# A change to a kernel

A Trainium2 kernel in Tile. Each change is traced through the code before it is run; then its result is given, and at the end why.

## The inputs

From the reference program:

~~~python
D_MODEL = 1024
BATCH = 1
SEQ = 512
DEPTH = 1
CONV_DIM = 512
CONV_WIDTH = 31
GLA_HEADS = 4
GLA_DK = 128
GLA_DV = 256
GLA_LOWRANK = 16
GLA_TAU = 16.0
GLA_CHUNK = 64
QK_DIM = GLA_HEADS * GLA_DK
V_DIM = GLA_HEADS * GLA_DV
N_BRANCH = 2
N_GROUPS = 4
EXPERTS_PER_GROUP = 8
N_EXPERTS = N_GROUPS * EXPERTS_PER_GROUP
TOP_K = 2
D_EXPERT = 512
EPS = 1e-6
N_MOD = 6
IN_SIZES = (2 * CONV_DIM, QK_DIM, QK_DIM, V_DIM, V_DIM, GLA_LOWRANK, N_BRANCH * D_MODEL)
IN_DIM = 2 * CONV_DIM + 2 * QK_DIM + 2 * V_DIM + GLA_LOWRANK + N_BRANCH * D_MODEL
kernel_name = "hybrid_conv_gla_hmoe_adaln_block"
_drawn_inputs = setup_inputs
def setup_inputs(seed: int = 0) -> dict:
    key = jax.random.key(seed)
    ks = jax.random.split(key, 32)
    f32 = jnp.float32
    L, D = DEPTH, D_MODEL
    def nrm(k, shape, scale):
        return jax.random.normal(k, shape, f32) * scale
    def gain(k, shape):
        return 1.0 + 0.05 * jax.random.normal(k, shape, f32)
    return {
        "x": jax.random.normal(ks[0], (BATCH, SEQ, D), f32),
        "c": jax.random.normal(ks[1], (BATCH, D), f32),
        "w_ada": nrm(ks[2], (L, D, N_MOD * D), 0.5 * D ** -0.5),
        "b_ada": nrm(ks[3], (L, N_MOD * D), 0.02),
        "g_norm1": gain(ks[4], (L, D)),
        "w_in": nrm(ks[5], (L, D, IN_DIM), D ** -0.5),
        "w_dw": nrm(ks[6], (L, CONV_WIDTH, 1, CONV_DIM), CONV_WIDTH ** -0.5),
        "b_dw": nrm(ks[7], (L, CONV_DIM), 0.02),
        "g_conv_ln": gain(ks[8], (L, CONV_DIM)),
        "b_conv_ln": nrm(ks[9], (L, CONV_DIM), 0.02),
        "w_conv_pw": nrm(ks[10], (L, CONV_DIM, D), CONV_DIM ** -0.5),
        "b_conv_pw": nrm(ks[11], (L, D), 0.02),
        "w_a2": nrm(ks[12], (L, GLA_LOWRANK, QK_DIM), GLA_LOWRANK ** -0.5),
        "b_a2": nrm(ks[13], (L, QK_DIM), 0.02),
        "g_gla_norm": gain(ks[14], (L, V_DIM)),
        "w_gla_o": nrm(ks[15], (L, V_DIM, D), V_DIM ** -0.5),
        "w_out": nrm(ks[16], (L, D, D), D ** -0.5),
        "g_norm2": gain(ks[17], (L, D)),
        "w_router_g": nrm(ks[18], (L, D, N_GROUPS), D ** -0.5),
        "b_router_g": nrm(ks[19], (L, N_GROUPS), 0.01),
        "w_router_e": nrm(ks[20], (L, D, N_EXPERTS), D ** -0.5),
        "b_router_e": nrm(ks[21], (L, N_EXPERTS), 0.01),
        "w1": nrm(ks[22], (L, N_EXPERTS, D, D_EXPERT), D ** -0.5),
        "w3": nrm(ks[23], (L, N_EXPERTS, D, D_EXPERT), D ** -0.5),
        "w2": nrm(ks[24], (L, N_EXPERTS, D_EXPERT, D), D_EXPERT ** -0.5),
        "w_ada_f": nrm(ks[25], (D, 2 * D), 0.5 * D ** -0.5),
        "b_ada_f": nrm(ks[26], (2 * D,), 0.02),
        "g_final": gain(ks[27], (D,)),
    }
def setup_inputs(seed=0):
    import zlib
    import numpy as np
    out = dict(_drawn_inputs(seed))
    spreads = {}
    factors = {'b_ada': 3.148,
     'g_norm1': 4.174,
     'b_dw': 8.0,
     'g_conv_ln': 6.823,
     'b_conv_ln': 23.778,
     'b_conv_pw': 23.677,
     'b_a2': 8.0,
     'g_gla_norm': 7.477,
     'g_norm2': 3.353,
     'b_router_g': 8.0,
     'b_router_e': 31.064}
    for name, (base, spread) in spreads.items():
        noise = np.random.default_rng([zlib.crc32(name.encode()), seed]).standard_normal(out[name].shape)
        drawn = base * np.exp(spread * noise) if base else spread * noise
        out[name] = __import__('jax').numpy.asarray(drawn.astype(out[name].dtype))
    for name, factor in factors.items():
        out[name] = (out[name] * factor).astype(out[name].dtype)
    return out
~~~

## The kernel

This version passes the check below. Parts that the changes do not touch are left out, as marked.

~~~python
from contextlib import ExitStack
import concourse.bass as bass
import concourse.tile as tile
from concourse import mybir
from concourse._compat import with_exitstack
from concourse.masks import make_identity
F32 = mybir.dt.float32
F32R = mybir.dt.float32r
BF16 = mybir.dt.bfloat16
I32 = mybir.dt.int32
U32 = mybir.dt.uint32
AF = mybir.ActivationFunctionType
ALU = mybir.AluOpType
PSUM = bass.MemoryType.PSUM
P = 128
S = 512
D = 1024
ND = D // P
NT = S // P
CONV = 512
NC = CONV // P
WID = 31
H = 4
DK = 128
DV = 256
RANK = 16
TAU = 16.0
NG = 4
EPG = 8
NE = NG * EPG
NR = NG + NE
NP = NE // 2
DE = 512
CAP = 64
EMPTY = 1024
EPS = 1e-6
QSCALE = DK ** -0.5
BIG = 3.0e38
OFF_Q = 2 * CONV
OFF_K = OFF_Q + H * DK
OFF_V = OFF_K + H * DK
OFF_R = OFF_V + H * DV
OFF_A1 = OFF_R + H * DV
OFF_G = OFF_A1 + RANK
CW = 256
LO_EVERY = 2
BEHIND = 150
WARM = 30, 5, 5
AHEAD = 1
NEXT = 3
DIRECT = {0: 0}
NW = 14
TAIL = [[(c, c + 256) for c in range(0, 1024, 256)], [(0, 256), (256, 512), (512, 640), (640, 768), (768, 896), (896, 1024)]]
@with_exitstack
def kernel_body(ctx: ExitStack, tc: tile.TileContext, a, dbg=None):
    nc = tc.nc
    V, A, G, T, SY = nc.vector, nc.scalar, nc.gpsimd, nc.tensor, nc.sync
    def tt(out, in0, in1, op):
        return V.tensor_tensor(out, in0, in1, op=op)
    def stt(out, in0, scalar, in1, op0, op1):
        return V.scalar_tensor_tensor(out, in0, scalar, in1, op0=op0, op1=op1)
    def split(src, hi, lo):
        A.copy(hi, src)
        tt(lo, src, hi.bitcast(F32), ALU.subtract)
    NOSYNC = mybir.DependencyInfo(mybir.DependencyClass.NoSync, mybir.DependencyReason.DATA)
    raw_ins = lambda ins: getattr(ins, "ins", ins)
    def after(ins, other):
        tc.add_manual_dep(raw_ins(ins), raw_ins(other).name, NOSYNC, reason="order")
    cp = ctx.enter_context(tc.tile_pool(name="cp", bufs=1))
    ps = ctx.enter_context(tc.tile_pool(name="ps", bufs=1, space=PSUM))
    ctx.enter_context(tc.manual_schedule(engines={mybir.EngineType.SP}))
    plo_stack, pa_stack = ExitStack(), ExitStack()
    plo = plo_stack.enter_context(tc.tile_pool(name="plo", bufs=1))
    pa = pa_stack.enter_context(tc.tile_pool(name="pa", bufs=1))
    LOW = {"raw": (4, D), "raw8": (2, 2 * D), "hi": (2, D), "lo": (3, D), "zy": (9, 512), "yc": (8, 512), "v": (4, D), "qk": (8, 512), "tmp": (4, 512), "acc": (2, D)}
    HIGH = {"sr": (4, D), "b": (4, 512), "dd": (2, 512), "mm": (2, 512), "attn": (2, 512),
            "eb": (1, 512), "kd": (1, 512), "kt": (1, 512)}
    def tl(tag, name, shape=None, dt=F32):
        n, w = LOW.get(tag) or HIGH[tag]
        return (plo if tag in LOW else pa).tile([P, w] if shape is None else list(shape), dt, tag=tag, bufs=n, name=name)
    for tag in 'acc yc raw8 zy v qk hi lo raw tmp'.split():
        tl(tag, "place_" + tag)
    def bank(tag, name):
        n = {"mm": 3, "bg": 1, "tr": 2, "g": 2}[tag]
        return ps.tile([P, 512], F32, tag=tag, bufs=n, name=name)
    rows0 = pa.tile([8, P], F32, tag="rows", bufs=4, name="rows0")
    rows1 = pa.tile([24, P], F32, tag="rows", bufs=4, name="rows1")
# ... lines 88 to 90 left out
    def load_x(t):
        xin[t] = tl("v", f"x{t}")
        SY.dma_start(xin[t], a["x"][0, t * P:(t + 1) * P, :])
    def load_ada(j):
        if j % 2 == 0 or j == ND - 1:
            whole = tl("raw8", f"adaw{j}", (P, ND, 2, P))
            adaw[j, 0], adaw[j, 1] = whole[:, 0:4], whole[:, 4:8]
        else:
            adaw[j, 0], adaw[j, 1] = (tl("raw", f"adaw{j}_{h}", (P, 4, 2, P)) for h in range(2))
        for h in range(2):
            for g in range(2):
                SY.dma_start(adaw[j, h][:, :, g, :], w_ada[:, 4 * h:4 * h + 4, g * D + j * P:g * D + (j + 1) * P])
    def load_w(j):
        wst[j] = tl("zy", f"wst{j}", (P, 2, CW))
        SY.dma_start(wst[j], w_in[:, j, 0:2 * CONV].rearrange("p (g f) -> p g f", g=2)[:, :, 0:CW])
    SY.dma_start(rows0, a["c"].rearrange("b (k p) -> (b k) p", p=P))
# ... lines 107 to 112 left out
    wa1 = pa.tile([P, ND, RANK], F32, name="wa1")
# ... lines 114 to 120 left out
    rows2 = pa.tile([WID * NC, P], F32, tag="rows", bufs=4, name="rows2")
    rows3 = pa.tile([28, P], F32, tag="rows", bufs=4, name="rows3")
    rows5 = pa.tile([24, P], F32, tag="rows", bufs=4, name="rows5")
    rows4 = pa.tile([24, P], F32, tag="rows", bufs=4, name="rows4")
    cols6 = plo.tile([P, 3, ND], F32, name="cols6")
# ... lines 126 to 138 left out
    ident = cp.tile([P, P], F32, name="ident")
    make_identity(nc, ident)
    fold = cp.tile([P, NR], F32, name="fold")
    tt(fold, ident[:, 0:NR], ident[:, 64:64 + NR], ALU.add)
    epsc = cp.tile([P, 1], F32, name="epsc")
    V.memset(epsc, EPS)
    tri = pa.tile([P, P], F32, name="tri")
    G.memset(tri, 1.0 / TAU)
    G.affine_select(tri, tri, [[1, P]], ALU.is_ge, 0.0, base=0, channel_multiplier=-1)
    onesc = plo.tile([P, P], F32, name="onesc")
    V.memset(onesc, 1.0 / CONV)
    onesr = plo.tile([P, P], F32R, name="onesr")
    A.activation(onesr, onesc, AF.Copy, scale=float(CONV))
    ones = onesr.bitcast(F32)
    upto = cp.tile([P, P], BF16, name="upto")
    G.memset(upto, 1.0)
    G.affine_select(upto, upto, [[1, P]], ALU.is_ge, 0.0, base=0, channel_multiplier=-1)
    onesb = cp.tile([P, P], BF16, name="onesb")
# ... lines 157 to 161 left out
    slotno = cp.tile([P, P], F32, name="slotno")
# ... lines 163 to 169 left out
    grp = cp.tile([P, NE], U32, name="grp")
    for q in range(NG):
        V.memset(grp[:, q * EPG:(q + 1) * EPG], q + NG)
    lvs = cp.tile([P, 8], F32, name="lvs")
# ... lines 174 to 176 left out
    for l in range(7):
        masks[l] = pa.tile([P, P], U32, name=f"mask{l}")
# ... lines 179 to 182 left out
    A.copy(wa1h, zeros)
    pt = bank("tr", "pt_c0")
    turn_c = T.transpose(pt[:, 0:ND], rows0, ident[0:ND, 0:ND])
    cact = cp.tile([P, ND], F32, name="cact")
    silu = A.activation(cact, pt[:, 0:ND], AF.Silu)
    pw = bank("bg", "warm")
    def warm(n, behind):
        for _ in range(n):
            after(T.matmul(pw, onesb, onesb.unsqueeze(1).to_broadcast([P, 4, P]), start=True, stop=True), behind)
    warm(WARM[0], turn_c)
    ssrx = pa.tile([P, 2, NT], F32, name="ssrx")
# ... lines 194 to 198 left out
        after(A.activation(junk, xin[t], AF.Square, accum_out=ssx[:, t:t + 1]), tab)
    A.activation(rx, ssx, AF.Sqrt, bias=epsc, scale=1.0 / D)
    V.reciprocal(rx, rx)
    def scale_x(c):
        for t in range(NT):
            xs = xin[t][:, c * 512:(c + 1) * 512]
            if c or t < NT - 1:
                ins = A.activation(xs, xs, AF.Copy, scale=rx[:, t:t + 1])
                if c:
                    after(ins, ufs[1 + t // 2])
            else:
                G.tensor_scalar(xs, xs, rx[:, t:t + 1], None, op0=ALU.mult)
    scale_x(0)
    chain = [None]
    uhi = cp.tile([P, ND, S], F32R, tag="U", bufs=2, name="uhi")
    ulo = cp.tile([P, ND, S], F32R, tag="U", bufs=2, name="ulo")
    pa1 = bank("g", "pa1")
    def passes(mm, o, ahi, alo, bhi, blo, first, last):
        mm(o, ahi, bhi, start=first, stop=False)
        mm(o, ahi, blo, start=False, stop=False)
        mm(o, alo, bhi, start=False, stop=last)
    sums, ufs, px = [], [], {}
    cols1 = pa.tile([P, 24], F32, name="cols1")
    g1b = pa.tile([P, ND], F32, name="g1b")
    def first_columns():
        pt = bank("tr", "pt_c1")
        T.transpose(pt[:, 0:24], rows1, ident[0:24, 0:24])
        after(V.tensor_copy(cols1, pt[:, 0:24]), sums[0][2])
        stt(g1b, cols1[:, 8:16], 1.0, cols1[:, 16:24], ALU.add, ALU.mult)
    direct = lambda j: range(ND - DIRECT.get(j, 0), ND)
    def sum_rows(j):
        ac, ac2 = (tl("zy", f"ac{j}_{i}", (P, 2 * P)) for i in range(2))
        for k in range(ND - len(direct(j))):
            w = adaw[j, k // 4][:, k % 4].rearrange("p g f -> p (g f)")
            o = (ac, ac2)[k % 2]
            if k < 2:
                ins = V.tensor_scalar(o, w, cact[:, k:k + 1], None, op0=ALU.mult)
                if sums:
                    after(ins, sums[-1][1])
            else:
                stt(o, w, cact[:, k:k + 1], o, ALU.mult, ALU.add)
        ins = tt(ac, ac, ac2, ALU.add)
        sums.append([ac, ins, ins])
    def turn(j):
        px[j] = bank("tr", f"px{j}")
        for t in range(NT):
            turned_x = T.transpose(px[j][:, t * P:(t + 1) * P], xin[t][:, j * P:(j + 1) * P], ident)
        return turned_x
    def modulation(j):
        ac = sums[j][0]
        pc = bank("g", f"pc{j}")
        for g in range(2):
            for k in direct(j):
                T.matmul(pc[:, g:g + 1], adaw[j, k // 4][:, k % 4, g], cact[:, k:k + 1], start=(g == 0 and k == direct(j)[0]), stop=False)
        for g in range(2):
            summed = T.matmul(pc[:, g:g + 1], ac[:, g * P:(g + 1) * P], ones[:, 0:1], start=(g == 0 and not direct(j)), stop=(g == 1))
        ab = pa.tile([P, 2], F32, tag="ab", bufs=2, name=f"ab{j}")
        if j == 0:
            tt(ab[:, 0:1], pc[:, 0:1], cols1[:, j:j + 1], ALU.add)
            sums[0][1] = stt(ab[:, 1:2], pc[:, 1:2], cols1[:, 16 + j:17 + j], g1b[:, j:j + 1], ALU.mult, ALU.add)
        else:
            A.activation(ab[:, 0:1], pc[:, 0:1], AF.Identity, bias=cols1[:, j:j + 1])
            A.activation(ab[:, 1:2], pc[:, 1:2], AF.Identity, bias=g1b[:, j:j + 1], scale=cols1[:, 16 + j:17 + j])
        uf = tl("qk", f"uf{j}")
        A.activation(uhi[:, j, :], px[j], AF.Identity, bias=ab[:, 0:1], scale=ab[:, 1:2])
        chain[0] = A.activation(uf, px[j], AF.Identity, bias=ab[:, 0:1], scale=ab[:, 1:2])
        G.tensor_tensor(ulo[:, j, :], uf, uhi[:, j, :].bitcast(F32), op=ALU.subtract)
        ufs.append(chain[0])
        return summed
    whi, wlo = {}, {}
    def split_w(j):
        whi[j] = tl("tmp", f"whi0_{j}", (P, 2, CW), F32R)
        wlo[j] = tl("yc", f"wlo0_{j}", (P, 2, CW), F32R)
        copy = A.copy(whi[j], wst[j])
        if j:
            after(copy, ufs[j - 1])
        G.tensor_tensor(wlo[j], wst[j], whi[j].bitcast(F32), op=ALU.subtract)
    with tc.manual_schedule(engines={mybir.EngineType.PE}):
        sum_rows(0)
        warm(WARM[1], turn(0))
        first_columns()
        warm(WARM[2], modulation(0))
        after(A.copy(wa1h[:, :, 0:RANK], wa1), ufs[0])
        G.tensor_tensor(wa1h[:, :, RANK:32], wa1, wa1h[:, :, 0:RANK].bitcast(F32), op=ALU.subtract)
        for i in range(1, 3):
            G.tensor_copy(wa1h[:, :, 32 * i:32 * i + 32], wa1h[:, :, 0:32].bitcast(F32))
        split_w(0)
        turn(1)
        acc0 = [bank("mm" if i < 3 else "bg", f"acc0_{i}") for i in range(4)]
        for j in range(ND):
            if j + 3 < ND:
                load_ada(j + 3)
                load_w(j + 3)
            elif j + 3 == ND:
                load_rows()
            if j + 1 < ND:
                sum_rows(j + 1)
            prods = [(acc0[i], whi[j][:, i // 2, i % 2 * P:(i % 2 + 1) * P], wlo[j][:, i // 2, i % 2 * P:(i % 2 + 1) * P]) for i in range(4)]
            for i, (o, wh, wl) in enumerate(prods):
                if i == NEXT and j + 1 < ND:
                    modulation(j + 1)
                    split_w(j + 1)
                T.matmul(o, wh, uhi[:, j, :], start=(j == 0), stop=False)
                T.matmul(o, wl, uhi[:, j, :], start=False, stop=False)
            if j == 1:
                scale_x(1)
            for i in range(max(j - 1, 0), j if j + 1 < ND else ND) if j else ():
                for u in (uhi, ulo):
                    T.matmul(pa1, wa1h[:, i, :], u[:, i, :], start=(i == 0 and u is uhi), stop=(i == ND - 1 and u is ulo))
            for o, wh, wl in prods:
                T.matmul(o, wh, ulo[:, j, :], start=False, stop=(j == ND - 1))
            if j + 2 < ND:
                turn(j + 2)
    modulated, chain[0] = chain[0], None
    after(A.activation(ssx[:, 0:1], epsc, AF.Tanh), modulated)
    background, rate = [], [0]
    turn, lo_v = [0], [2]
    def low_part(lo, raw, hi):
        turn[0] += 1
        (V if turn[0] % LO_EVERY < lo_v[0] else G).tensor_tensor(lo, raw, hi.bitcast(F32), op=ALU.subtract)
    class stream:
        def __init__(self):
            self.first = True
        def mm(self, *args, **kw):
            ins = T.matmul(*args, **kw)
            if self.first and chain[0] is not None:
                after(ins, chain[0])
            self.first = False
            self.last = ins
        def end(self):
            chain[0] = self.last
    def piece(src, name):
        shape = list(src.shape)
        raw = tl("raw", "raw" + name, shape)
        SY.dma_start(raw, src)
        hi = tl("hi", "hi" + name, shape, F32R)
# ... lines 335 to 345 left out
    def feature_tile(w, f, uh, ul, evac, name, tag="mm"):
        n = w.shape[1]
        so = stream()
        hi, lo = piece(w[:, :, f * P:(f + 1) * P], f"{name}{f}")
        o = bank(tag, f"fm{name}{f}")
        for k in range(n):
            passes(so.mm, o, hi[:, k, :], lo[:, k, :], uh(k), ul(k), k == 0, k == n - 1)
        so.end()
        evac(o)
    def feature_major(off, evac, tags=("mm", "mm")):
        for i in range(CW // P):
            feature_tile(w_in[:, :, off:off + CW], i, lambda k: uhi[:, k, :], lambda k: ulo[:, k, :],
                         lambda o, i=i: evac(i, o), f"w{off}_", tags[i])
    def token_major(off, evac):
        so = stream()
        os = [bank("mm", f"tm{off}_{q}") for q in range(2)]
        for kh in range(2):
            hi, lo = piece(w_in[:, 4 * kh:4 * kh + 4, off:off + CW], f"w{off}_{kh}")
            for t in range(NT):
                oh = os[t // 2][:, (t % 2) * CW:(t % 2 + 1) * CW]
                us = slice(t * P, (t + 1) * P)
                for kk in range(4):
                    k = 4 * kh + kk
                    passes(so.mm, oh, uhi[:, k, us], ulo[:, k, us], hi[:, kk, :], lo[:, kk, :],
                           k == 0 and t % 2 == 0, k == ND - 1 and t % 2 == 1)
        so.end()
        for q in range(2):
            evac(q, os[q].rearrange("p (t f) -> p t f", t=2))
    cols2 = pa.tile([P, WID * NC], F32, name="cols2")
    pt = bank("tr", "pt_c2")
    T.transpose(pt[:, 0:WID * NC], rows2, ident[0:WID * NC, 0:WID * NC])
    V.tensor_scalar(cols2, pt[:, 0:WID * NC], 0.5, None, op0=ALU.mult)
    cols3 = plo.tile([P, 28], F32, name="cols3")
    pt = bank("tr", "pt_c3")
    T.transpose(pt[:, 0:28], rows3, ident[0:28, 0:28])
    V.tensor_copy(cols3, pt[:, 0:28])
    cols4 = plo.tile([P, 24], F32, name="cols4")
    pt = bank("tr", "pt_c4")
    T.transpose(pt[:, 0:24], rows4, ident[0:24, 0:24])
    V.tensor_copy(cols4, pt[:, 0:24])
    cols5 = cp.tile([P, 24], F32, name="cols5")
    pt = bank("tr", "pt_c5")
    T.transpose(pt[:, 0:24], rows5, ident[0:24, 0:24])
    V.tensor_copy(cols5, pt[:, 0:24])
    gq = plo.tile([P, ND], F32, name="gq")
    V.tensor_scalar(gq, cols3[:, 20:28], 0.25, None, op0=ALU.mult)
    bpwh = plo.tile([P, ND], F32, name="bpwh")
    V.tensor_scalar(bpwh, cols3[:, 12:20], 0.5, None, op0=ALU.mult)
    z = [tl("zy", f"z{i}") for i in range(NC)]
    y = [tl("zy", f"y{i}") for i in range(NC)]
    def conv_taps(ct):
        wc = lambda w: cols2[:, w * NC + ct:w * NC + ct + 1]
        acc = bank("bg", f"conv{ct}")
        A.activation(acc, z[ct], AF.Identity, bias=cols3[:, ct:ct + 1], scale=wc(WID - 1))
        for w in range(WID - 2, -1, -1):
            s = WID - 1 - w
            stt(acc[:, s:], z[ct][:, 0:S - s], wc(w), acc[:, s:], ALU.mult, ALU.add)
        A.copy(y[ct], acc)
    def gate(ct, pz, pg):
        sg = tl("tmp", f"sg{ct}")
        A.activation(sg, pg, AF.Tanh, scale=0.5)
        stt(z[ct], sg, 1.0, pz, ALU.add, ALU.mult)
    gate(0, acc0[0], acc0[2])
    gate(1, acc0[1], acc0[3])
    held, gate_of = {}, [None]
# ... lines 411 to 450 left out
    def ev_q(base):
        def ev(i, o):
            for t in range(NT):
                A.activation(qb[t][:, base + i, :], o[:, t * P:(t + 1) * P], AF.Copy, scale=QSCALE)
        return ev
    def ev_k(base):
        def ev(i, o):
            for t in range(NT):
                A.copy(kb[t][:, base + i, :], o[:, t * P:(t + 1) * P])
        return ev
# ... lines 461 to 465 left out
    attn = {}
    def scores(t):
        b = held["b", t]
        at = tl("attn", f"attn{t}", (P, H, P))
        attn[t] = at
# ... lines 471 to 519 left out
        def ev_v(q, o, c=c):
            for g in range(2):
                A.copy(vt[2 * q + g][:, c * CW:(c + 1) * CW], o[:, g, :])
        token_major(OFF_V + c * CW, ev_v)
    s1 = tl("yc", "csum")
    for ct in range(1, NC):
        tt(s1, y[ct], y[0] if ct == 1 else s1, ALU.add)
    pmean = bank("tr", "pmean")
    T.matmul(pmean, onesc, s1, start=True, stop=True)
    for ct in range(NC):
# ... lines 530 to 532 left out
    for ct in range(1, NC):
        q = tl("yc", f"sq{ct}")
        A.activation(q, y[ct], AF.Square)
        tt(s2, s2, q, ALU.add)
    pvar = bank("tr", "pvar")
    T.matmul(pvar, onesc, s2, start=True, stop=True)
    rstd = pvar
# ... lines 540 to 544 left out
    for ct in range(NC):
        tt(y[ct], y[ct], rstd, ALU.mult)
        A.activation(y[ct], y[ct], AF.Silu, bias=cols3[:, 8 + ct:9 + ct], scale=cols3[:, 4 + ct:5 + ct])
        yhi.append(tl("zy", f"yhi{ct}", dt=F32R))
        ylo.append(tl("zy", f"ylo{ct}", dt=F32R))
        split(y[ct], yhi[ct], ylo[ct])
    for c in range(4):
        def ev_r(q, o, c=c):
            th = tl("tmp", f"th{c}_{q}", (P, 2, CW))
            gate_of[0] = A.activation(th, o, AF.Tanh, scale=0.5)
            for g in range(2):
                stt(sr[2 * q + g][:, c * CW:(c + 1) * CW], th[:, g, :], 1.0, o[:, g, :], ALU.add, ALU.mult)
        token_major(OFF_R + c * CW, ev_r)
    st = pa.tile([P, H, DV], F32, name="st")
    so = pa.tile([P, NT, H], F32, name="so")
    def block(t):
        b = held["b", t]
        at = attn[t]
        po = [bank("tr", f"po{t}_{i}") for i in range(2)]
        if t > 0:
            eb = tl("eb", f"eb{t}", (P, H, P))
# ... lines 566 to 572 left out
        if t + 1 < NT:
# ... lines 574 to 582 left out
            el = pa.tile([P, H], F32, tag="el", bufs=1, name=f"el{t}")
            A.activation(el, b[:, :, P - 1], AF.Exp)
            for i in range(2):
                pst = bank("g", f"pst{t}_{i}")
                for g in range(2):
# ... lines 588 to 591 left out
                    else:
                        stt(st[:, h, :], st[:, h, :], el[:, h:h + 1], pst[:, g * DV:(g + 1) * DV], ALU.mult, ALU.add)
        for h in range(H):
            jk = tl("kd", f"jk{t}_{h}", (P, DV))
# ... lines 596 to 611 left out
    for k in range(ND):
# ... lines 613 to 615 left out
        else:
            oh.append((tl("qk", f"ohi{k}", dt=F32R), tl("qk", f"olo{k}", dt=F32R)))
        pt = bank("tr", f"pot{k}")
        for t in range(NT):
            T.transpose(pt[:, t * P:(t + 1) * P], sr[t][:, k * P:(k + 1) * P], ident)
        A.activation(oh[k][0], pt, AF.Copy, scale=gq[:, k:k + 1])
        stt(oh[k][1], pt, gq[:, k:k + 1], oh[k][0].bitcast(F32), ALU.mult, ALU.subtract)
    pa_stack.close()
    pr = ctx.enter_context(tc.tile_pool(name="pr", bufs=1, side="right", reuse_waits="tile"))
    ga2r = pr.tile([P, D], F32, name="ga2r")
    SLOTS = {"rows": 1, "wo0": 2, "wo1": 2}
    def big(tag, name, shape, dt=F32):
        return pr.tile(list(shape), dt, tag=tag, bufs=SLOTS[tag], name=name)
    plate = []
    def late(tag, name, n=1, shape=(P, 512), dt=F32):
        return plate[0].tile(list(shape), dt, tag=tag, bufs=n, name=name)
# ... lines 632 to 634 left out
    def load_wo(c, k4):
        if c:
            rows = pslab.tile([P, 4, 512], F32, tag="slab", bufs=NW, name=f"woraw{k4}")
# ... lines 638 to 654 left out
    def ada_sums(src, col, name):
        def step(k2):
            if k2 == 0:
                held_acc[name] = tl("acc", f"acc_{name}")
            acc = held_acc[name]
            w = tl("raw8", f"aw_{name}{k2}", (P, 2, D))
            after(A.dma_start(w, src[:, 2 * k2:2 * k2 + 2, col:col + D]), last_gate)
            for e in range(2):
                k = 2 * k2 + e
                if k == 0:
                    V.tensor_scalar(acc, w[:, e], cact[:, 0:1], None, op0=ALU.mult)
                else:
                    stt(acc, w[:, e], cact[:, k:k + 1], acc, ALU.mult, ALU.add)
        return [lambda k=k: step(k) for k in range(ND // 2)]
    def ada_col(outs, col, name, src=w_ada):
        def finish():
            acc = held_acc[name]
            with tc.high_priority():
                for z, (out, bias, gain, order) in enumerate(outs):
# ... lines 674 to 682 left out
                    if gain is not None:
                        stt(out, out, 1.0, gain, ALU.add, ALU.mult)
        return ada_sums(src, col, name) + [finish]
    def ada_row(out, src, col, bias, gain, name):
        def finish():
# ... lines 688 to 695 left out
            for i in range(2):
# ... lines 697 to 706 left out
                else:
                    stt(out[:, cs], o, 1.0, out[:, cs], ALU.add, ALU.mult)
        return ada_sums(src, col, name) + [finish]
    a2c, b2c, afc, bfc, a2x, b2x = (cp.tile([P, ND], F32, name=n) for n in ("a2c", "b2c", "afc", "bfc", "a2x", "b2x"))
    PLAIN, DENSE = "p (k i) -> p k i", "p (i k) -> p k i"
# ... lines 712 to 721 left out
        def ev_g0(i, o, c=c):
            yc.append(tl("yc", f"yc{2 * c + i}"))
            A.activation(yc[-1], o, AF.Tanh, scale=0.5)
# ... lines 725 to 728 left out
    for c in range(4):
        hi, lo = piece(w_pw[:, :, c * CW:(c + 1) * CW], f"pw{c}")
        for i in range(2):
# ... lines 732 to 738 left out
            A.activation(o, o, AF.Identity, bias=bpwh[:, f:f + 1], scale=0.5)
            stt(yc[f], yc[f], 1.0, o, ALU.add, ALU.mult)
    th1 = []
    for c in range(4):
        def ev_g1(i, o, c=c):
            th1.append(tl("zy", f"th1_{2 * c + i}"))
            A.activation(th1[-1], o, AF.Tanh, scale=0.5)
        feature_major(OFF_G + D + c * CW, ev_g1)
    w_go = a["w_gla_o"][0].rearrange("(k p) f -> p k f", p=P)
    mhi = cp.tile([P, ND, S], F32R, tag="U", bufs=2, name="mhi")
    mlo = cp.tile([P, ND, S], F32R, tag="U", bufs=2, name="mlo")
    def ev_m(f):
        def ev(o):
            stt(th1[f], th1[f], 1.0, o, ALU.add, ALU.mult)
            tt(yc[f], yc[f], th1[f], ALU.add)
            split(yc[f], mhi[:, f, :], mlo[:, f, :])
        return ev
    for f in range(ND):
        feature_tile(w_go, f, lambda k: oh[k][0], lambda k: oh[k][1], ev_m(f), "go")
    rate[0] = len(background)
    while background:
        background.pop(0)()
    plo_stack.close()
    pb = ctx.enter_context(tc.tile_pool(name="pb", bufs=1, reuse_waits="tile"))
    hx = pb.tile([P, NT, D], F32, name="hx")
    ohs = pb.tile([P, NT, NE], BF16, name="ohs")
    posf = pb.tile([P, NT, NE], F32, name="posf")
    sp = pb.tile([P, NT, NP], F32, name="sp")
    wp = pb.tile([P, NT, NP, 4], F32R, name="wp")
    ss2 = pb.tile([P, NT, 2], F32, name="ss2")
    r2 = pb.tile([P, NT], F32, name="r2")
    gm = pb.tile([P, NT, 8], F32, name="gm")
    em = pb.tile([P, NT, 8], F32, name="em")
    first = pb.tile([P, NT, NE], BF16, name="first")
    second = pb.tile([P, NT, NE], BF16, name="second")
    lgs = pb.tile([P, NT, NG + NR], F32, name="lgs")
    sel0 = pb.tile([P, NT, 2 * P], F32R, name="sel0")
    pd = ctx.enter_context(tc.tile_pool(name="pd", bufs=1, space=bass.MemoryType.DRAM))
    rowsd = pd.tile([S, D], F32, name="rowsd")
    pslab = ctx.enter_context(tc.tile_pool(name="pslab", bufs=1, reuse_waits="tile"))
    plate_stack = ExitStack()
    plate.append(plate_stack.enter_context(tc.tile_pool(name="plate", bufs=1, reuse_waits="tile")))
# ... lines 781 to 783 left out
    def half_slab(shape, name):
        i = count[0]
        count[0] += 1
        tag = order[i] if i < len(order) else ring[(i - len(order)) % len(ring)]
        if tag == "slab":
            return pslab.tile(list(shape), F32, tag="slab", bufs=NW, name=name)
        return big(tag, name, shape)
    def loads(wts, name, tail=()):
        got = {}
        def step(key, src):
            got[key] = half_slab(src.shape, f"{name}{key[0]}{key[1]}{key[2]}")
            SY.dma_start(got[key], src)
        def rest():
            for e in range(2):
                got["w3", e, 1] = half_slab((P, 4, DE), f"{name}w3{e}1")
            for k in range(0, 4, 2):
                for e in range(2):
                    SY.dma_start(got["w3", e, 1][:, k:k + 2], wts("w3", e)[:, 4 + k:6 + k, :])
        def part(i, c0, c1):
            w = half_slab((P, 2, 4, c1 - c0), f"{name}w2part{i}")
            for e in range(2):
                got["w2", e, i] = w[:, e]
                SY.dma_start(w[:, e], wts("w2", e)[:, :, c0:c1])
# ... lines 807 to 811 left out
        steps = [lambda key=key, src=src: step(key, src) for key, src in todo]
        if len(tail) == len(TAIL[1]):
            steps[-2:] = [rest]
        return got, steps + [lambda i=i, p=p: part(i, *p) for i, p in enumerate(tail)]
# ... lines 816 to 822 left out
    def weights(p):
        while todo and count[0] < 12 * p + 8 + len(order):
            todo.pop(0)()
        return gots[p]
    for k4 in range(2):
        load_wo(1, k4)
    spare = pslab.tile([P, 4, 512], F32, tag="slab", bufs=NW, name="spare")
# ... lines 830 to 836 left out
    for _ in range(AHEAD):
# ... lines 838 to 844 left out
    def router_constants():
        tt(wrb.rearrange("p e k -> p k e"), wr[:, :, 0:NR], b2c.unsqueeze(2).to_broadcast([P, ND, NR]), ALU.mult)
        V.tensor_reduce(const, wrb, mybir.AxisListType.X, ALU.add)
        tt(wr, wr, a2c.unsqueeze(2).to_broadcast([P, ND, 64]), ALU.mult)
        ones = late("ones", "ones2", 1, (P, P))
        V.memset(ones, 1.0)
        pl = bank("g", "plgb")
        T.matmul(pl[:, 0:NR], ones, const, start=True, stop=True)
        tt(const, pl[:, 0:NR], br, ALU.add)
    half_logits, banks, outs = {}, {}, {}
    def turned(t, c):
        pt = bank("tr", f"pu{t}{c}")
        for k in range(4):
            T.transpose(pt[:, k * P:(k + 1) * P], hx[:, t, c * 512 + k * P:c * 512 + (k + 1) * P], ident)
        u2t = spare[:, (t + c) % 2].rearrange("p (k i) -> p k i", k=4)
        A.copy(u2t.rearrange("p k i -> p (k i)"), pt)
        half_logits[t, c] = u2t
    def logits_half(t, c):
        u2t = half_logits[t, c]
        pl = bank("tr", f"pl{t}{c}")
        for k in range(4):
            e = k % 2
            T.matmul(pl[64 * e:64 * e + 64, 0:P], wr[:, 4 * c + k, :], u2t[:, k, :], start=(k < 2), stop=(k >= 2), tile_position=(0, 64 * e))
        lh = late("lh", f"lh{t}{c}", 8, (P, P))
        A.copy(lh, pl[:, 0:P])
        half_logits[t, c] = lh
    def logits(t):
        banks[t] = bank("g", f"pfp{t}")
        for c in range(2):
            T.matmul(banks[t][:, 0:NR], half_logits[t, c], fold, start=(c == 0), stop=(c == 1))
    def out_pass(o, t, c, k):
        us = slice(t * P, (t + 1) * P)
        passes(T.matmul, o, mhi[:, k, us], mlo[:, k, us], wo[c, k][0], wo[c, k][1], k == 0, k == ND - 1)
    def residual(t, c):
        cs = slice(c * 512, (c + 1) * 512)
        tt(hx[:, t, cs], hx[:, t, cs], outs[t, c], ALU.add)
    def squares(t, c):
        A.activation(spare[:, 3], hx[:, t, c * 512:(c + 1) * 512], AF.Square, accum_out=ss2[:, t, c:c + 1])
    def part(t, k):
        if k == 0:
            outs[t, 1] = bank("mm", f"wo{t}_1")
        out_pass(outs[t, 1], t, 1, k)
    def rms(t):
        sq = small("sq", 1, str(t))
        tt(sq, ss2[:, t, 0:1], ss2[:, t, 1:2], ALU.add)
        A.activation(r2[:, t:t + 1], sq, AF.Sqrt, bias=epsc, scale=1.0 / D)
        V.reciprocal(r2[:, t:t + 1], r2[:, t:t + 1])
    def small(n, w, name, dt=F32):
        return late("r_" + n, f"r_{n}{name}", 2, (P, w), dt)
    def route(t):
        sm = lambda n, w, dt=F32: small(n, w, str(t), dt)
        lg = lgs[:, t, :]
        stt(lg[:, NG:NG + NR], banks[t][:, 0:NR], r2[:, t:t + 1], const, ALU.mult, ALU.add)
        lm = lms[:, t, :]
        V.max(out=gm[:, t, :], in_=lg[:, 0:2 * NG])
        gi = sm("gi", 8, U32)
        V.max_index(out=gi, in_max=gm[:, t, :], in_values=lg[:, 0:2 * NG])
# ... lines 902 to 904 left out
        V.max(out=em[:, t, :], in_=lm)
        ei = sm("ei", 8, U32)
        V.max_index(out=ei, in_max=em[:, t, :], in_values=lm)
# ... lines 908 to 911 left out
    def positions(t):
        sm = lambda n, w, dt=F32: small(n, w, str(t), dt)
        pp = banks[t][:, P:P + NE]
        for q in range(t):
            T.matmul(pp, onesb, ohs[:, q, :], start=(q == 0), stop=False)
        T.matmul(pp, upto, ohs[:, t, :], start=(t == 0), stop=True)
        d = sm("d", NE)
        tt(d, pp, ohs[:, t, :], ALU.mult)
        tt(sp[:, t, :], d[:, 0:NP], d[:, NP:NE], ALU.subtract)
        for q in range(2):
            V.tensor_scalar(sel0[:, t, q * P:(q + 1) * P], slotno, sp[:, t, q:q + 1], None, op0=ALU.is_equal)
        A.copy(posf[:, t, :], pp)
    def split_row(t):
        us = slice(t * P, (t + 1) * P)
        for c in range(2):
            row = hx[:, t, c * 512:(c + 1) * 512].rearrange("p (i k) -> p k i", k=ND)
            half = slice(us.start + c * 64, us.start + c * 64 + 64)
            hi = mhi[:, :, half]
            A.activation(hi, row, AF.Copy, scale=r2[:, t:t + 1])
            lo = mlo[:, :, half]
            u = scaled[:, t % 2, :, c * 64:c * 64 + 64]
            A.activation(u, row, AF.Copy, scale=r2[:, t:t + 1])
            G.tensor_tensor(lo, u, hi.bitcast(F32), op=ALU.subtract)
        SY.dma_start(rowsd[us], scaled[:, t % 2].rearrange("p k i -> p (k i)"))
    def token_weights(t, last):
        sm = lambda n, w: pb.tile([P, w], F32, tag="w_" + n, bufs=2, name=f"w_{n}{t}")
# ... lines 938 to 941 left out
        exp = A.activation(eg, lgs[:, t, NG:2 * NG], AF.Exp, bias=ng, accum_out=sg)
        after(exp, last)
        dv = sm("dv", 1)
        tt(dv, em[:, t, 1:2], em[:, t, 0:1], ALU.subtract)
        ed = sm("ed", 1)
        after(A.activation(ed, dv, AF.Exp), last)
        den = sm("den", 1)
        stt(den, ed, 1.0, sg, ALU.add, ALU.mult)
        w0 = sm("w0", 1)
        V.reciprocal(w0, den)
# ... lines 952 to 954 left out
        V.tensor_scalar(comb, first[:, t, :], w0, None, op0=ALU.mult)
        stt(comb, second[:, t, :], w1, comb, ALU.mult, ALU.add)
        whole = comb[:, 0:NP]
        tt(whole, whole, comb[:, NP:NE], ALU.add)
# ... lines 959 to 966 left out
    def gather(o, kk, t, sel):
        w = sel.shape[-1]
        for k2 in range(2):
            k = 2 * kk + k2
            us = slice(t * P, (t + 1) * P)
            for u in (mhi, mlo):
                T.matmul(o[:, k2 * 256:k2 * 256 + w], u[:, k, us], sel[:, t],
                         start=(t == 0 and k2 == 0 and u is mhi), stop=(t == NT - 1 and k2 == 1 and u is mlo))
    gathered = []
    def gather_first(t, kk):
        if t == 0:
            gathered.append(bank("mm" if kk else "bg", f"gxf{kk}"))
        gather(gathered[kk], kk, t, sel0)
    STEPS = {"W": part, "T": turned, "L": logits_half, "F": logits, "N": rms, "R": route, "P": positions,
             "S": split_row, "G": gather_first, "E": residual, "Q": squares}
    ORDER = """E00 E10 E20 E30 T00 W00 W01 T10 L00 W02 W03 T20 L10 W04 W05 Q00 T30 L20 W06 W07 Q10 L30 Q20 Q30
# ... lines 983 to 1000 left out
    nli = pb.tile([P, 1], I32, name="nli")
    def count_passes():
        pcn = bank("g", "pcn")
        for t in range(NT):
            T.matmul(pcn[:, 0:NE], onesb, ohs[:, t, :], start=(t == 0), stop=(t == NT - 1))
        mx = pb.tile([P, 1], F32, name="mx")
        V.tensor_reduce(mx, pcn[:, 0:NE], mybir.AxisListType.X, ALU.max)
        lv = pb.tile([P, 8], F32, name="lv")
        V.tensor_scalar(lv, lvs, mx, None, op0=ALU.is_lt)
        nl = pb.tile([P, 1], F32, name="nl")
        V.tensor_reduce(nl, lv, mybir.AxisListType.X, ALU.add)
        V.tensor_copy(nli, nl)
    plate_stack.close()
    px = ctx.enter_context(tc.tile_pool(name="px", bufs=1, reuse_waits="tile"))
    base = pb.tile([P, 1], F32, name="base")
    V.memset(base, 0.0)
    WORK = {"back": 1, "wsl": 4, "h": 3}
    def wk(tag, name, shape, dt=F32):
        return px.tile(list(shape), dt, tag=tag, bufs=WORK[tag], name=name)
    def slots(name):
        d, ok = wk("h", "slots" + name, [P, 4, P])[:, 0:2].rearrange("p i (t e) -> i p t e", t=NT)
        V.tensor_scalar(d, posf, base, None, op0=ALU.subtract)
        V.tensor_scalar(ok, d, 0.0, None, op0=ALU.is_gt)
        tt(ok, ok, ohs, ALU.mult)
        tt(d, d, ok, ALU.mult)
        tt(sp, d[:, :, 0:NP], d[:, :, NP:NE], ALU.subtract)
    def final(name, behind=None):
        rows = half_slab((P, 2, D), f"rows{name}")
        for j, col in enumerate((afc, bfc)):
            for c in range(2):
                o = bank("tr", f"prow{name}{j}{c}")
                for k in range(4):
                    T.transpose(o[:, k * P:(k + 1) * P], col[:, 4 * c + k:4 * c + k + 1].to_broadcast([P, P]), ident)
# ... lines 1034 to 1036 left out
        ss = px.tile([P, 3, NT], F32, tag="f_ss", name="ss" + name)
        r = px.tile([P, NT], F32, tag="f_r", name="r" + name)
# ... lines 1039 to 1041 left out
        def norm(t, i, c0, c1, eng):
            cs = slice(c0, c1)
            h, o = ha[t // 2][:, t % 2], out[t // 2][:, t % 2]
            A.activation(o[:, cs], hx[:, t, cs], AF.Square, scale=D ** -0.5, accum_out=ss[:, i, t:t + 1])
            eng.tensor_tensor(h[:, cs], hx[:, t, cs], rows[:, 0, cs], op=ALU.mult)
        def root(t, i):
            A.activation(r[:, t:t + 1], ss[:, i, t:t + 1], AF.Sqrt, bias=r[:, t:t + 1] if i else epsc)
        def add(i):
            stt(r, ss[:, i], epsc, ss[:, i - 1], ALU.add, ALU.add)
        def write(t, end=D):
            h, o, inv = ha[t // 2][:, t % 2], out[t // 2][:, t % 2], r[:, t:t + 1]
            V.reciprocal(inv, inv)
            if end < D:
                A.activation(o[:, end:], h[:, end:], AF.Copy, scale=inv)
                G.tensor_tensor(o[:, end:], o[:, end:], rows[:, 1, end:], op=ALU.add)
            stt(o[:, :end], h[:, :end], inv, rows[:, 1, :end], ALU.mult, ALU.add)
            for cs in (slice(0, end), slice(end, D)) if end < D and t in [0, 1, 2, 3] else [slice(0, D)]:
                SY.dma_start(a["out"][0, t * P:(t + 1) * P, cs], o[:, cs])
        return norm, add, root, write
    def slot_weights(q, pair, name, rows=False):
        pw = bank("g", f"pw{name}{q}")
        for t in range(NT):
            T.matmul(pw[:, 0:4], sel0[:, t, q * P:(q + 1) * P], pair[1][:, t], start=(t == 0), stop=(t == NT - 1))
        both = wk("wsl", f"wsl{name}{q}", [P, 2])
        w, at = both[:, 0:1], both[:, 1:2].bitcast(I32)
        V.tensor_reduce(w, pw[:, 0:2], mybir.AxisListType.X, ALU.add)
        if not rows:
            return w
        V.tensor_scalar(at, pw[:, 2:3], float(EMPTY), None, op0=ALU.add)
        return w, at
    def fetch(n, cols, name):
        both = cp.tile([P, 4, D], F32, tag="U", bufs=2, name="xg" + name)
        xg, room = both[:, 0:2], both[:, 2:4]
        wcol = {}
        for q in range(n):
            for t in range(NT):
                V.tensor_scalar(sel0[:, t, q * P:(q + 1) * P], slotno, cols(q)[0][:, t], None, op0=ALU.is_equal)
            wcol[q], at = slot_weights(q, cols(q), name, True)
            G.indirect_dma_start(xg[:, q], None, rowsd, bass.IndirectOffsetOnAxis(at.bitcast(U32), 0), bounds_check=S - 1, oob_is_err=False)
        return xg, wcol, room
    def experts(n, cols, wts, name, early=False, tail=False):
        NSL = n * P
        xts, wcol, back, res, s1s, hts, rooms = [], {}, [], [], {}, {}, []
        halves = [slice(0, 2), slice(2, 4)] if tail else [slice(0, 4)]
        def rows(ready=None):
            xt = big("rows", "xt" + name, [P, ND, 2 * P])
            xts.append(xt)
            for kk in range(ND // 2):
                if early:
                    o = gathered[kk]
                else:
                    o = bank("bg" if kk % 2 == 0 else "tr", f"gx{name}{kk}")
                    for k2 in range(2):
                        for q in range(n):
                            c = k2 * 256 + q * P
                            T.transpose(o[:, c:c + P], ready[0][:, q, (2 * kk + k2) * P:(2 * kk + k2 + 1) * P], ident)
                for k2 in range(2):
                    k = 2 * kk + k2
                    os = o[:, k2 * 256:k2 * 256 + NSL]
                    if k2 == 0:
                        last = A.activation(xt[:, k, 0:NSL], os, AF.Identity, bias=b2x[:, k:k + 1], scale=a2x[:, k:k + 1])
                    else:
                        V.tensor_scalar(xt[:, k, 0:NSL], os, a2x[:, k:k + 1], b2x[:, k:k + 1], op0=ALU.mult, op1=ALU.add)
            if early:
                for t in range(NT):
                    token_weights(t, last)
                rooms.append(cp.tile([P, 4, D], F32, tag="U", bufs=2, name="room" + name)[:, 2:4])
            else:
                wcol.update(ready[1])
                rooms.append(ready[2])
        def slot_rows(q):
            pt = bank("tr", f"pbk{name}{q}")
            for t in range(NT):
                T.transpose(pt[:, t * P:(t + 1) * P], sel0[:, t, q * P:(q + 1) * P].bitcast(F32), ident)
            b = rooms[0][:, 0, q * S:(q + 1) * S].bitcast(F32R)
            A.copy(b, pt)
            back.append(b)
            if early:
                wcol[q] = slot_weights(q, cols(q), name)
# ... lines 1121 to 1133 left out
        def turned(q):
            pt = bank("tr", f"pht{name}{q}")
            for f in range(4):
                T.transpose(pt[:, f * P:(f + 1) * P], s1s[q][:, f], ident)
            ht = hts[q] = wk("back" if tail and q == 0 else "h", f"ht{name}{q}", [P, 4, P])
            for h in halves:
                A.copy(ht[:, h], pt.rearrange("p (f s) -> p f s", f=4)[:, h])
        def outputs(q):
# ... lines 1142 to 1145 left out
            def products(c, c0, c1):
                o = prods[c] = bank("g" if tail else "mm", f"po{name}{q}{c}")[:, 0:c1 - c0]
                for f in range(4):
                    for e in range(2):
                        T.matmul(o[64 * e:64 * e + 64, :], ht[:, f, 64 * e:64 * e + 64], w["w2", e, c][:, f, :] if tail else w["w2", e, f // 2][:, f % 2, c0:c1],
                                 start=(f == 0), stop=(f == 3), tile_position=(0, 64 * e))
            def high(c, c0, c1):
                stt(prods[c], prods[c], ws, ga2r[:, c0:c1], ALU.mult, ALU.mult)
                A.copy(ohl[:, 0, c0:c1], prods[c])
            def low(c, c0, c1):
                tt(ohl[:, 1, c0:c1], prods[c], ohl[:, 0, c0:c1].bitcast(F32), ALU.subtract)
            return products, high, low
        pieces = [(0, 512), (512, D)]
        def second(q):
            steps = outputs(q)
            for c, p in enumerate(pieces):
                for f in steps:
                    f(c, *p)
        def combine(qs, c0, c1, t):
            o = bank("mm", f"pc{name}{t}{c0}{qs[0]}")[:, 0:c1 - c0]
            for z in qs:
                for i in range(2):
                    T.matmul(o, back[z][:, t * P:(t + 1) * P], res[z][:, i, c0:c1],
                             start=(z == qs[0] and i == 0), stop=(z == qs[-1] and i == 1))
            tt(hx[:, t, c0:c1], hx[:, t, c0:c1], o, ALU.add)
        def joins():
            for p in pieces:
                for t in range(NT):
                    combine(range(n), *p, t)
        def ending(behind):
            m = [outputs(0)]
            norm, add, root, write = final(f"f{name}", behind)
            def last_pair():
                layer(1, "b")
                turned(1)
                m.append(outputs(1))
            sums = {"A": (0, 512), "B": (512, 768), "C": (768, D)}
            def join(x, t):
                combine([1], *sums[x], t)
                norm(t, "ABC".index(x), *sums[x], V if (x, t) in (('A', 3), ('C', 1), ('C', 3)) else G)
            STEPS = {"M": lambda q, c: m[q][0](c, *TAIL[q][c]), "H": lambda q, c: m[q][1](c, *TAIL[q][c]), "L": lambda q, c: m[q][2](c, *TAIL[q][c]),
                     "X": last_pair, "J": lambda c, t: combine([0], 512 * c, 512 * c + 512, t), "S": lambda t: add(t), "R": lambda t: root(t, 2), "W": lambda t: write(t, (640, 640, 640, 640)[t])}
            STEPS.update({x: lambda t, x=x: join(x, t) for x in sums})
            ORDER = """M00 H00 L00 M01 H01 L01 M02 H02 J00 J01 L02 J02 J03 M03 H03 L03 J10 J11 J12 J13 X
# ... lines 1190 to 1196 left out
    NGR = NP // 2
    X = [experts(2, pair_columns(g), lambda q, g=g: weights(2 * g + q), f"g{g}_", g == 0, g == NGR - 1) for g in range(NGR)]
# ... lines 1199 to 1228 left out
    with tc.For_i(0, more):
        V.tensor_scalar(base, base, float(CAP), None, op0=ALU.add)
        slots("m")
        with tc.For_i(0, NP) as p:
            spc = px.tile([P, NT, 1], F32, tag="spc", name="spc")
            V.tensor_copy(spc, sp[:, :, bass.ds(p, 1)])
            wpc = px.tile([P, NT, 1, 4], F32R, tag="wpc", name="wpc")
# ... lines 1236 to 1247 left out
        norm, add, root, write = final("r_")
# ... lines 1249 to 1252 left out
_INS = ["x", "c", "w_ada", "b_ada", "g_norm1", "w_in", "w_dw", "b_dw", "g_conv_ln", "b_conv_ln",
# ... lines 1254 to 1256 left out
def kernel(**inputs):
# ... lines 1258 to 1262 left out
    for name in _INS:
        v = np.ascontiguousarray(inputs[name])
        arrays[f"in_{name}"] = v
        aps[name] = nc.dram_tensor(f"in_{name}", v.shape, mybir.dt.from_np(v.dtype), kind="ExternalInput").ap()
    aps["out"] = nc.dram_tensor("out_0", (1, S, D), F32, kind="ExternalOutput").ap()
# ... lines 1268 to 1272 left out
~~~

## The check

Each version is built for the chip and then run in the instruction-level simulator with its race detector on. The run must end, and the outputs must be finite and agree with the reference within bounds. A version can fail by a data race, a semaphore race, a deadlock, NaN or inf, wrong values, a read of memory that it has not written, or a refusal by the build. The simulator fills memory that was never written with NaN and refuses most reads of bytes that still belong to an earlier tile. Tile gives a tile its slot at its first write; tiles of one tag take their slots in the order in which the code first writes them, while other ready work may be reordered; a deadlock over slots is found when the kernel is built.

## Change 1, to the kernel above

~~~diff
--- before.py
+++ after.py
@@ -227,17 +227,17 @@
         stt(g1b, cols1[:, 8:16], 1.0, cols1[:, 16:24], ALU.add, ALU.mult)
     direct = lambda j: range(ND - DIRECT.get(j, 0), ND)
     def sum_rows(j):
-        ac, ac2 = (tl("zy", f"ac{j}_{i}", (P, 2 * P)) for i in range(2))
-        for k in range(ND - len(direct(j))):
+        ac = tl("zy", f"ac{j}", (P, 2 * P))
+        run = running[:, 0:2 * P]
+        last = ND - len(direct(j)) - 1
+        for k in range(last + 1):
             w = adaw[j, k // 4][:, k % 4].rearrange("p g f -> p (g f)")
-            o = (ac, ac2)[k % 2]
-            if k < 2:
-                ins = V.tensor_scalar(o, w, cact[:, k:k + 1], None, op0=ALU.mult)
+            if k == 0:
+                ins = V.tensor_scalar(run, w, cact[:, k:k + 1], None, op0=ALU.mult)
                 if sums:
                     after(ins, sums[-1][1])
             else:
-                stt(o, w, cact[:, k:k + 1], o, ALU.mult, ALU.add)
-        ins = tt(ac, ac, ac2, ALU.add)
+                ins = stt(ac if k == last else run, w, cact[:, k:k + 1], run, ALU.mult, ALU.add)
         sums.append([ac, ins, ins])
     def turn(j):
         px[j] = bank("tr", f"px{j}")
@@ -274,6 +274,7 @@
             after(copy, ufs[j - 1])
         G.tensor_tensor(wlo[j], wst[j], whi[j].bitcast(F32), op=ALU.subtract)
     with tc.manual_schedule(engines={mybir.EngineType.PE}):
+        running = bank("tr", "running")
         sum_rows(0)
         warm(WARM[1], turn(0))
         first_columns()
@@ -283,7 +284,6 @@
         for i in range(1, 3):
             G.tensor_copy(wa1h[:, :, 32 * i:32 * i + 32], wa1h[:, :, 0:32].bitcast(F32))
         split_w(0)
-        turn(1)
         acc0 = [bank("mm" if i < 3 else "bg", f"acc0_{i}") for i in range(4)]
         for j in range(ND):
             if j + 3 < ND:
@@ -295,6 +295,8 @@
                 sum_rows(j + 1)
             prods = [(acc0[i], whi[j][:, i // 2, i % 2 * P:(i % 2 + 1) * P], wlo[j][:, i // 2, i % 2 * P:(i % 2 + 1) * P]) for i in range(4)]
             for i, (o, wh, wl) in enumerate(prods):
+                if i == NEXT - 1 and j + 1 < ND:
+                    turn(j + 1)
                 if i == NEXT and j + 1 < ND:
                     modulation(j + 1)
                     split_w(j + 1)
@@ -307,8 +309,6 @@
                     T.matmul(pa1, wa1h[:, i, :], u[:, i, :], start=(i == 0 and u is uhi), stop=(i == ND - 1 and u is ulo))
             for o, wh, wl in prods:
                 T.matmul(o, wh, ulo[:, j, :], start=False, stop=(j == ND - 1))
-            if j + 2 < ND:
-                turn(j + 2)
     modulated, chain[0] = chain[0], None
     after(A.activation(ssx[:, 0:1], epsc, AF.Tanh), modulated)
     background, rate = [], [0]
~~~

### Trace

1. Hunks in the diff's order.
 - `sum_rows`: `ac`, `ac2` (two "zy" tiles of `(P, 2 * P)`) become one "zy" tile `ac` and a view `run = running[:, 0:2 * P]`. The product chain accumulates in `run`, and its last step writes `ac`.
 - Before `sum_rows(0)`: `running = bank("tr", "running")`, one `[P, 512]` F32 PSUM tile, tag "tr".
 - `turn(1)` ahead of the loop is removed.
 - In the loop: `turn(j + 1)` is issued at `i == NEXT - 1`, that is i = 2.
 - At the loop's end: `turn(j + 2)` is removed.

2. Arithmetic of the new chain. `DIRECT = {0: 0}`, so `direct(j)` is `range(8, 8)` for j = 0, empty, and the same by default for every other j. `last` is 7.
 - k = 0 writes `run = w0 * c0`; k = 1 to 6 do `run = w_k * c_k + run`; k = 7 writes `ac = w7 * c7 + run`.
 - The sum has all eight terms. Rounding order differs from the two-way sum, by fp32 rounding only.
 - `sums.append([ac, ins, ins])` now holds the k = 7 instruction, which `first_columns` reads as `sums[0][2]`. The value side closes: `ac` is fully written over its 256 columns before `modulation` multiplies it with `ones`.

3. Operand legality. `stt(run, w, cact, run)` has a PSUM output in F32 (4 bytes), one PSUM tensor input (`run`), one SBUF tensor (`w`) and an SBUF pointer scalar. The Trainium skill's PSUM page allows VectorE at most one tensor input from PSUM and requires 4-byte writes; both hold. 256 columns are 1 KiB, inside one 2 KiB bank. The `ac` step has an SBUF output and the same inputs. Legal.

4. First write of `running`: `V.tensor_scalar(run, ...)` at k = 0 overwrites all 256 columns used, so no unwritten bytes are read. Each later `sum_rows(j)` restarts with k = 0. The in-place chain is on one engine, with Tile supplying the waits. Closed by that k = 0 line.

5. "zy" pool, `"zy": (9, 512)`: the change takes one tile per j instead of two, beside `wst{j}`. Pressure falls, and `ac` is read by the `modulation` matmuls. No growth of SBUF.

6. PSUM space: `{"mm": 3, "bg": 1, "tr": 2, "g": 2}` totals 8 banks, with `running` inside the two "tr" slots. No refusal for space. The question is then whether two "tr" slots suffice while `running` lives.

7. Lifetime of `running`. Its accessors are in `sum_rows(0)`, called before the loop, and `sum_rows(j + 1)` for j = 0 to 6, that is `sum_rows(1)` to `sum_rows(7)`. The Tile release of a tile depends on all accessors, so its slot returns only after the k = 7 step of `sum_rows(7)`, issued at loop trip j = 6. Until then only one "tr" slot circulates.

8. "tr" tiles by hand, in code order of first write:
 - `pt_c0`: written by `turn_c = T.transpose(pt[:, 0:ND], rows0, ...)`, read by `silu`. Slot 0.
 - `running`: first written in `sum_rows(0)`, which needs `cact`, hence after `silu`. It can take slot 1, or slot 0 once `pt_c0` is free; either way one slot is left.
 - `px0`: first written in `turn(0)`, taking the remaining slot once `pt_c0` is released after `silu`.
 - `pt_c1`: first written in `first_columns()` by `T.transpose(pt[:, 0:24], rows1, ...)`. Both slots are now held, by `running` and `px0`.

9. Can `px0` be released before `pt_c1` gets a slot? Its readers are in `modulation(0)`: `A.activation(uhi[:, j, :], px[j], AF.Identity, bias=ab[:, 0:1], scale=ab[:, 1:2])` and the same for `uf`. They need `ab0`. For j = 0, `tt(ab[:, 0:1], pc[:, 0:1], cols1[:, j:j + 1], ALU.add)` reads `cols1`, and the `stt` for `ab[:, 1:2]` reads `cols1` and `g1b`.
 - `cols1` is written by `V.tensor_copy(cols1, pt[:, 0:24])`, whose source is `pt_c1`. `g1b` is computed from `cols1`.
 - Hence `px0` release needs `ab0`, which needs `cols1`, which needs `pt_c1`, which needs a "tr" slot.

10. Can `running` be released instead? Its release needs `sum_rows(7)`. At j = 1, k = 0, `after(ins, sums[-1][1])` orders the chain behind `sums[0][1]`, which `modulation(0)` replaced with the `stt` on `ab[:, 1:2]`. That `stt` reads `cols1`, so even `sum_rows(1)` stands behind `pt_c1`. The second slot is blocked by the same cycle.

11. Could `pt_c1` be placed earlier than `px0`? Same-tag tiles are first written in code order, and the PE block is under `tc.manual_schedule(engines={mybir.EngineType.PE})`: `turn(0)` precedes `first_columns()`. No reordering opens the cycle. In the version before, `pt_c1` took the slot freed by `pt_c0` while `px0` held the other, since `running` did not exist; that agrees with its passing.

12. Remaining moves, briefly. `turn(j + 1)` at i = 2 precedes `modulation(j + 1)` at i = 3, so `px[j + 1]` is written under its name before its reads; for j = 0 this is `px1`, the last is `px7` at j = 6, guarded by `j + 1 < ND`. With one circulating slot, `px{j+1}` would follow the reads of `px{j}` in `modulation(j)`, issued one trip earlier; that part is serial but not cyclic. `scale_x(1)` at j = 1 rescales columns 512 onward, which `turn(4)`, issued at j = 3, first reads. That part closes. The omitted lines of `load_rows` and the like do not decide the cycle.

13. Weighing. Values, legality, space and moved transposes close. The slot cycle of steps 8 to 11 holds on every schedule: `pt_c1` waits for a slot held by `px0` or `running`, and both wait for `cols1` out of `pt_c1`. The forecast is a deadlock over "tr" slots, met when the kernel is built, before any data is computed.

Verdict before the run: it deadlocks (chance of passing: 3 in 100).

### Result

The version deadlocked.

~~~text
DeadlockException: Deadlock detected!
Tile attn2_2624 (needed by I-2625, InstMemset from kernel.py::471) is waiting for a slot of tag 'attn' of pool 'pa' (bufs=2); all of that tag's slots are held by attn0_1805, attn1_1946.
Tile pt_c1_266 (needed by I-267, InstMatmult from kernel.py::225) is waiting for a slot of tag 'tr' of pool 'ps' (bufs=2); all of that tag's slots are held by px0_256, running_246.
If the tiles on a line above must be live at the same time, raise bufs= for their tag or give some of them another tag.
  line 1268, in kernel: with tile.TileContext(nc, schedule_with_timeline_sim=True) as tc:
~~~

## Trying a fix

Steps 8 to 11 found it: pt_c1_266 waits at line 225 for "tr" (bufs=2), held by px0_256 and running_246; the attn2_2624 line looks downstream. pt_c1 needs a bank outside "tr"; "mm" has three idle until acc0, and all eight banks are allotted.

~~~diff
--- before.py
+++ after.py
@@ -222,5 +222,5 @@
     g1b = pa.tile([P, ND], F32, name="g1b")
     def first_columns():
-        pt = bank("tr", "pt_c1")
+        pt = bank("mm", "pt_c1")
         T.transpose(pt[:, 0:24], rows1, ident[0:24, 0:24])
         after(V.tensor_copy(cols1, pt[:, 0:24]), sums[0][2])
~~~

pt_c1 then waits for neither px0 nor running, so cols1, ab0 and the release of px0 can follow. acc0 takes three "mm" banks, one of them after the copy into cols1, which needs only sum_rows(0). Each later px reuses one slot after the previous uf, and running ends before pt_c2. PSUM stays at eight banks. Left-out lines and the changed fp32 summation order are the remaining, small risks. Chance of passing: 88 in 100.

The patched version passed the check.

The run confirms that moving `pt_c1` to "mm" lets the build end and the check pass, so the patch cures the fault; it was not run on a chip. The change stays whole; one `acc0` bank takes the slot that `pt_c1` leaves, which adds no new wait for the copy, since the first `acc0` products read `uhi[:, 0, :]`, which already needs `cols1`. The forecast's "needs only sum_rows(0)" is false: that copy also needs the transpose of `rows1`. The pass also bears out that the `attn2` line was downstream, since the patch leaves "attn" at two slots. Calling `first_columns()` before `turn(0)` should also do, untested.

## Why change 1 failed

A tile keeps its slot until all its accessors have run, and tiles of one tag are first written in code order. So a tag deadlocks when the release of every holder depends on the tile that waits for the next slot. The rule comes from Tile's slot allocation, which is settled at the build.

Before the change no "tr" tile lived from `sum_rows(0)` to `sum_rows(7)`: the partial sums were in "zy". `pt_c1` could take the slot that `pt_c0` had freed, while the other slot held the transposes that waited for `cols1`.

On a chip. The build stops while the instructions are being ordered, so no program exists and nothing reaches a chip.

The trace in hindsight. Steps 8 to 11 decided it, and the message bears out the holders and the waiting tile that they derive. The counts hold: the tags sum to 3 + 1 + 2 + 2 = 8 banks, `last` is 7, `sum_rows(7)` is issued at j = 6, and `turn(4)` at j = 3. The patched version bears out step 12 about one circulating slot: it keeps `running` in "tr" and passes, so that arrangement is not cyclic. The trace did not foresee the `attn2` line, whose lines are partly left out. The deciding steps did not rest on left-out lines.

To carry over. When a tile with a long life is added to a tag, list the tag's next tiles in order of first write and check that, whenever all slots are held, at least one holder's release does not depend on a tile still waiting for a slot of that tag.
